# A change to a kernel

A Trainium2 kernel in Tile. Each change is traced through the code before it is run; then its result is given, and at the end why.

## The inputs

From the reference program:

~~~python
D_MODEL = 1024
BATCH = 1
SEQ = 1024
DEPTH = 2
N_MIXERS = 2
N_A_LAYERS = (DEPTH + 1) // 2
N_B_LAYERS = DEPTH // 2
RMS_EPS = 1e-6
LRU_WIDTH = D_MODEL
LRU_HEADS = 4
LRU_BLOCK = LRU_WIDTH // LRU_HEADS
CONV_WIDTH = 4
LRU_C = 8.0
RWKV_HEAD = 64
RWKV_HEADS = D_MODEL // RWKV_HEAD
DECAY_LORA = 64
AAA_LORA = 64
GATE_LORA = 128
RWKV_GN_EPS = 64e-5
MEM_LEN = 256
MEM_HEADS = 4
MEM_HEAD_DIM = D_MODEL // MEM_HEADS
D_FF = 4 * D_MODEL
kernel_name = "hybrid_rglru_rwkv7_memxattn"
~~~

The reference program's inputs, by name, type and shape:

~~~text
x: float32 [1, 1024, 1024]
mem: float32 [1, 256, 1024]
ln_gains: float32 [2, 6, 1024]
mem_norm: float32 [1024]
a_conv_w: float32 [1, 4, 1024]
a_conv_b: float32 [1, 1024]
a_w_in: float32 [1, 1024, 2048]
a_b_in: float32 [1, 2048]
a_gate_w: float32 [1, 2, 4, 256, 256]
a_gate_b: float32 [1, 2, 4, 256]
a_lambda: float32 [1, 1024]
a_w_out: float32 [1, 1024, 1024]
a_b_out: float32 [1, 1024]
b_mu: float32 [1, 6, 1024]
b_w_rkv: float32 [1, 3, 1024, 1024]
b_w0: float32 [1, 1024]
b_w1: float32 [1, 1024, 64]
b_w2: float32 [1, 64, 1024]
b_a0: float32 [1, 1024]
b_a1: float32 [1, 1024, 64]
b_a2: float32 [1, 64, 1024]
b_g1: float32 [1, 1024, 128]
b_g2: float32 [1, 128, 1024]
b_k_k: float32 [1, 1024]
b_k_a: float32 [1, 1024]
b_r_k: float32 [1, 16, 64]
b_gn_g: float32 [1, 1024]
b_gn_b: float32 [1, 1024]
b_w_o: float32 [1, 1024, 1024]
c_w_q: float32 [2, 1024, 1024]
c_w_kv: float32 [2, 1024, 2048]
c_w_o: float32 [2, 1024, 1024]
m_w_up: float32 [2, 1024, 4096]
m_w_down: float32 [2, 4096, 1024]
~~~

## The kernel

This version passes the check below. Parts that the changes do not touch are left out, as marked.

~~~python
from contextlib import ExitStack
import concourse.bass as bass
import concourse.tile as tile
from concourse import mybir
from concourse.masks import make_identity
F32 = mybir.dt.float32
F32R = mybir.dt.float32r
AF = mybir.ActivationFunctionType
ALU = mybir.AluOpType
AX = mybir.AxisListType
# ... lines 11 to 22 stand in the diff
class Nothing:
    def __getattr__(self, name):
        return self
    def __getitem__(self, key):
        return self
    def __call__(self, *a, **k):
        return self
    def __iter__(self):
        return iter([self, self])
class Net:
    def __init__(self, ctx, tc, I, plan=None):
# ... lines 34 to 40 stand in the diff
        self.n = 0
        if self.rec:
            self.tc = self.nc = self.ctx = Nothing()
            ctx = tc = Nothing()
        else:
            self.tc, self.nc, self.ctx = tc, tc.nc, ctx
        self.cpool = ctx.enter_context(tc.tile_pool(name="cp", bufs=1))
        self.up = ctx.enter_context(tc.tile_pool(name="up", bufs=1))
        self.zp = ctx.enter_context(tc.tile_pool(name="zp", bufs=1))
        self.sp = ctx.enter_context(tc.tile_pool(name="sp", bufs=24))
        self.pstack = None
        self.psum_layout(4, 0)
# ... lines 53 to 59 left out
        self.mem = [self.unit() for _ in range(2)]
        for i, t in enumerate(self.mem):
# ... lines 62 to 71 left out
    def unit(self, dt=F32, tag="u"):
        return self.up.tile([128, 1024], dt, name=self.nm(tag), tag=tag, bufs=BUFS[tag])
    def half_big(self, shape, dt=F32):
        return self.zp.tile([128] + shape, dt, name=self.nm("z"), tag="z", bufs=2)
    def big(self, shape=(8, 512)):
        return [self.half_big(list(shape)) for _ in range(2)]
    def small(self, n=4):
        return self.sp.tile([128, 4], F32, name=self.nm("s"), tag="s")[:, :n]
    def psum_layout(self, two, one):
        if self.rec:
            self.pp = self.pq = Nothing()
            return
        if self.pstack is not None:
            self.pstack.close()
        self.pstack = self.ctx.enter_context(ExitStack())
        pool = lambda n, b: self.pstack.enter_context(self.tc.tile_pool(name=self.nm(n), bufs=b, space=PSUM))
        self.pp = pool("pp", two) if two else None
        self.pq = pool("pq", one) if one else None
    def psum(self):
        return self.pp.tile([128, 1024], F32, name=self.nm("p"), tag="p")
    def bank(self):
        return self.pq.tile([128, 512], F32, name=self.nm("q"), tag="q")
    def dram(self, shape, dt=F32):
        n = self.nm("d")
        return self.dp.tile(shape, dt, name=n, tag=n)
    def cols(self):
        nc, I = self.nc, self.I
        self.col_rows = rows = []
# ... lines 100 to 102 left out
        def add(name, ap, n):
            nonlocal pos
            rows.append((ap.rearrange("a (k p) -> (a k) p", p=128), pos, n * 8))
            self.coli[name] = pos
            pos += n * 8
# ... lines 108 to 123 left out
    def cols_fill(self, queue, upto):
# ... lines 125 to 132 left out
        p = self.part()
# ... lines 134 to 144 left out
        return t
    def split(self, src, h=None, l=None, view=None, eng=None):
        h = self.unit(F32R) if h is None else h
        l = self.unit(F32R) if l is None else l
        hv, lv = (h, l) if view is None else (view(h), view(l))
        self.nc.scalar.copy(hv, src)
        (eng or self.nc.vector).tensor_tensor(lv, src, hv, ALU.subtract)
        return h, l
    def load(self, desc):
# ... lines 154 to 168 stand in the diff
                f = (2 * desc[2] + i) * 128
                dma(t.rearrange("p (k f) -> p k f", f=128), w[:, f:f + 128].rearrange("(k p) f -> p k f", p=128))
            return two
        raw = self.unit()
        if kind == "f":
            dma(raw.rearrange("p (k f) -> p k f", f=128), w.rearrange("(k p) f -> p k f", p=128))
        elif kind == "k":
            n = 128 // len(w)
            for i, r in enumerate(w):
                dma(raw[i * n:i * n + n], r)
        elif kind == "g":
            for g in range(2):
                dma(raw[:, g * 512:g * 512 + 512].rearrange("p (k j) -> p k j", k=2),
                    w[g].rearrange("(k p) j -> p k j", p=128))
        elif kind == "v":
            dma(raw.rearrange("p (k f) -> p k f", f=256), w.rearrange("(k p) f -> p k f", p=128))
        return raw
# ... lines 186 to 192 stand in the diff
        while self.within(i, self.loaded, self.depth + self.ahead):
            self.raws[self.loaded] = self.load(self.plan[self.loaded])
            self.loaded += 1
            self.advance(i)
# ... lines 197 to 203 stand in the diff
            raw = self.raws.pop(j)
            kind = self.plan[j][0]
# ... lines 206 to 220 stand in the diff
        return self.take(("k", rows if isinstance(rows, list) else [rows]))
    def mm3(self, o, a, b, first, last, **kw):
        ah, al = a
        bh, bl = b
        mm = self.nc.tensor.matmul
        mm(o, ah, bh, start=first, stop=False, **kw)
        mm(o, ah, bl, start=False, stop=False, **kw)
        mm(o, al, bh, start=False, stop=last, **kw)
    def rstd(self, src, junk, n=D, eps=EPS, ss=None):
        nc = self.nc
        if ss is None:
            ss = self.small(1)
            nc.scalar.activation(junk, src, AF.Square, accum_out=ss)
# ... lines 234 to 243 left out
    def half(self, n=512, tiles=None):
        m = 1024 // n
        c = KT // m
        tiles = [self.unit(F32R) for _ in range(2 * c)] if tiles is None else tiles
        h, l = tiles[:c], tiles[c:]
        at = lambda t, k: t[k // m][:, (k % m) * n:(k % m) * n + n]
        return [(at(h, k), at(l, k)) for k in range(KT)]
    def transpose_in(self, xs, g, raw=None, dst=None):
        nc = self.nc
        n = 128 * len(xs)
# ... lines 254 to 261 stand in the diff
            h, l = dst[k]
            nc.scalar.activation(h, o, AF.Copy, scale=gc)
            if raw is not None:
                nc.scalar.activation(raw(k), o, AF.Copy, scale=gc)
                nc.gpsimd.tensor_tensor(l, raw(k), h, ALU.subtract)
            else:
                nc.vector.scalar_tensor_tensor(l, o, gc, h, ALU.mult, ALU.subtract)
        return dst
    def combine_in(self, xs, hf, g, B):
        nc = self.nc
        raw = B.setdefault("raw", {})
# ... lines 273 to 281 stand in the diff
        def parts(name, ts, big=False):
            if big:
                z = self.half_big([4, 1024], F32R)
                st = [z[:, i, :] for i in range(4)]
            else:
                st = [self.unit(F32R) for _ in range(4)]
            for i, t in enumerate(ts):
                self.split(t, st[i], st[2 + i])
            at = lambda o, k: st[o + k // 2][:, (k % 2) * 512:(k % 2) * 512 + 512]
            B[name] = [(at(0, k), at(2, k)) for k in range(4)]
        r = lambda h, j: [raw[h, 2 * j + i] for i in range(2)]
        if hf == 0:
            parts("b11", r(0, 0), True)
            parts("b21", r(0, 1), True)
            return
        b11, b21, b12, b22 = r(0, 0), r(0, 1), r(1, 0), r(1, 1)
        for i in range(2):
            nc.vector.tensor_sub(b11[i], b12[i], b11[i])
            nc.gpsimd.tensor_tensor(b12[i], b22[i], b12[i], ALU.subtract)
        t1, t3 = b11, b12
        parts("t1", t1)
        t2 = [self.unit() for _ in range(2)]
        for i in range(2):
            nc.vector.tensor_sub(t2[i], b22[i], t1[i])
            nc.gpsimd.tensor_tensor(b21[i], b21[i], t2[i], ALU.subtract)
        parts("t2", t2)
        parts("t3", t3)
        parts("b22", b22)
        parts("t4", b21)
        del B["raw"]
    def combine_w(self, two, first):
        nc = self.nc
        f0, f1 = two
        a, b = slice(0, 512), slice(512, 1024)
        s, t = self.unit(), self.unit()
        sub = lambda o, x, y: nc.gpsimd.tensor_tensor(o, x, y, ALU.subtract)
        nc.gpsimd.tensor_tensor(s[:, a], f1[:, a], f1[:, b], ALU.add)
        sub(s[:, b], s[:, a], f0[:, a])
        sub(t[:, a], f0[:, a], f1[:, a])
        sub(t[:, b], f0[:, b], s[:, b])
        sh, sl = self.split(s)
        th, tl = self.split(t)
        u = self.unit(F32R)
        self.split(f1[:, b], u[:, a], u[:, b])
        h, l = first
# ... lines 327 to 350 stand in the diff
            ks = slice(k * 128, k * 128 + 128)
            self.mm3(o, (h[:, ks], l[:, ks]), b[k], first and k == 0, last and k == 3, skip_group_check=True)
    def cphase(self, w, n, B, func, evac, ahead=2):
        nc = self.nc
        a, b = slice(0, 512), slice(512, 1024)
        st = {}
# ... lines 357 to 363 stand in the diff
            self.product(z, (h[:, b], l[:, b]), B["b21"], True, True)
            nc.vector.tensor_add(c0[:, a], c0[:, a], z)
            st[i] = x, c0, c1, two, first
        def finish(i):
            x, c0, c1, two, first = st[i]
            st[i] = x, [], c0, c1, self.combine_w(two, first)
        def p6(x, y, c0, c1, A):
# ... lines 371 to 377 stand in the diff
            self.product(x, A["s3"], B["t3"], False, False)
            nc.vector.tensor_add(c1[:, b], c1[:, b], x)
        def p3(x, y, c0, c1, A):
            self.product(y[0], A["s4"], B["b22"], False, True)
            nc.vector.tensor_add(c0[:, b], c0[:, b], y[0])
        def p4(x, y, c0, c1, A):
            self.product(x, A["a22"], B["t4"], False, True)
            nc.scalar.activation(c1[:, a], x, func)
        def end(i):
            c0, c1 = st.pop(i)[2:4]
            nc.scalar.activation(c0, c0, func)
            nc.scalar.activation(c1[:, b], c1[:, b], func)
            behind.append(evac(i, c0, c1))
        behind = []
# ... lines 392 to 414 stand in the diff
            ws = [self.wf(w, f) for f in pair]
            ps = [self.psum() for _ in pair]
            for hf in range(2):
                for (wh, wl), p in zip(ws, ps):
                    for k in range(KT):
                        ks = slice(k * 128, k * 128 + 128)
                        s = slice(hf * 512, hf * 512 + 512)
                        self.mm3(p[:, s], (wh[:, ks], wl[:, ks]), x[hf][k],
                                 k == 0, k == KT - 1)
                        if hf and self.between:
                            self.between.pop(0)()
                self.catch_up()
            for f, p in zip(pair, ps):
                evac(f, p)
    def tile_of(self, z):
        return lambda tt: z[tt // 4][:, :, (tt % 4) * 128:(tt % 4) * 128 + 128]
    def tphase(self, rows, z, post):
        zs = {}
        def zsplit(tt):
            if tt < 8:
                zs[tt] = self.split(z(tt), view=lambda t: t.rearrange("p (k t) -> p k t", t=128))
        zsplit(0)
        ws = [self.wk(r) for r in rows]
        zsplit(1)
        for tt in range(8):
            zsplit(tt + 2)
            zh, zl = zs.pop(tt)
            p = self.psum()
            for k in range(KT):
                ks = slice(k * 128, k * 128 + 128)
                wh, wl = ws[k]
                for n in range(2):
                    s = slice(n * 512, n * 512 + 512)
                    self.mm3(p[:, s], (zh[:, ks], zl[:, ks]), (wh[:, s], wl[:, s]), k == 0, k == KT - 1)
            post(tt, p)
    def catch_up(self):
        while self.later:
            self.later.pop(0)()
    def tail(self, grow, xsrc, xdst, nextg, raw=None, last=False, combine=False):
        nc = self.nc
# ... lines 455 to 460 stand in the diff
            xt.append(self.transpose_in(xs, nextg, None if raw is None else (lambda k: raw[hf][:, k, :])))
        todo, held = {}, {}
        def fetch(tt):
            if tt < 8 and tt not in held:
                held[tt] = self.unit()
                nc.sync.dma_start(held[tt], xsrc[tt * 128:tt * 128 + 128, :])
        def first(tt, src, ss):
            o = self.unit()
            r = self.rstd(src, o, ss=ss)
            for n in range(1 + FETCH[last]):
                fetch(tt + n)
            x = held[tt]
            def second():
                if last and tt >= HALVES:
                    for n in range(2):
                        s = slice(n * 512, n * 512 + 512)
                        y = self.unit()
                        nc.vector.scalar_tensor_tensor(y[:, s], src[:, s], r, gb[:, s], ALU.mult, ALU.mult)
                        nc.vector.tensor_add(y[:, s], y[:, s], x[:, s])
                        (nc.sync, nc.scalar)[n].dma_start(xdst[tt * 128:tt * 128 + 128, s], y[:, s])
                    return
                nc.vector.scalar_tensor_tensor(o, src, r, gb, ALU.mult, ALU.mult)
                nc.vector.tensor_add(x, o, x)
                nc.sync.dma_start(xdst[tt * 128:tt * 128 + 128, :], x)
                if last:
                    return
                rn = self.rstd(x, o)
                def third():
                    nc.vector.tensor_scalar(o, x, rn, None, ALU.mult)
                    st["xs"].append(o)
                    if tt % 4 == 3:
                        self.later.append(lambda xs=st["xs"]: turn(xs, tt // 4))
                        st["xs"] = []
                todo[tt, 2] = third
            todo[tt, 1] = second
# ... lines 496 to 502 stand in the diff
    def head(self, x, g, raw=None, beside=(0, 0)):
        xt = []
        ts = [self.unit() for _ in range(8)]
        for i, t in enumerate(ts):
            self.nc.sync.dma_start(t, x[i * 128:i * 128 + 128, :])
        for hf in range(2):
            xs = [self.prenorm_tile(t) for t in ts[hf * 4:hf * 4 + 4]]
            self.memkv(0, beside[hf])
            xt.append(self.transpose_in(xs, g, None if raw is None else (lambda k: raw[hf][:, k, :])))
        return xt
    def lncol(self, layer, i):
        return self.coli["ln"] + (layer * 6 + i) * 8
# ... lines 515 to 529 left out
    def rglru(self, xt, post):
        nc, I = self.nc, self.I
# ... lines 532 to 536 left out
        def u_head(hd):
            def evac(f, p):
# ... lines 539 to 546 left out
                conv[k] = (c, *self.split(c))
            self.fphase(w_in, [8 + 2 * hd, 9 + 2 * hd], xt, evac)
        def g_head(hd):
            wh, wl = self.take(("g", I["a_gate_w"][0, :, hd]))
            for j in range(2):
                k = 2 * hd + j
                t = []
                for g in range(2):
                    p = self.psum()
                    for hf in range(2):
                        s = slice(hf * 512, hf * 512 + 512)
                        for i in range(2):
                            o = (g * 2 + i) * 256 + j * 128
                            _, ch, cl = conv[2 * hd + i]
                            self.mm3(p[:, s], (wh[:, o:o + 128], wl[:, o:o + 128]), (ch[:, s], cl[:, s]), i == 0, i == 1)
                    y = self.unit()
                    nc.scalar.activation(y, p, AF.Tanh, bias=self.gbh[:, g * 8 + k:g * 8 + k + 1], scale=0.5)
                    t.append(y)
                t1, t2 = t
# ... lines 566 to 568 left out
                nc.scalar.activation(q, t1, AF.Exp, bias=sn, scale=sn)
                nc.scalar.activation(t1, t1, AF.Tanh, bias=sc, scale=sc)
                a = self.unit()
                nc.vector.scalar_tensor_tensor(a, q, 1.0, t1, ALU.add, ALU.mult)
                nc.vector.tensor_scalar(a, a, -1.0, 1.0, ALU.mult, ALU.add)
                nc.scalar.activation(t1, t1, AF.Sqrt, scale=0.25)
                nc.vector.scalar_tensor_tensor(t1, q, 1.0, t1, ALU.add, ALU.mult)
                nc.vector.scalar_tensor_tensor(t1, t2, 1.0, t1, ALU.add, ALU.mult)
                nc.vector.tensor_mul(t1, t1, conv[k][0])
                h = self.unit()
                nc.vector.tensor_tensor_scan(h, a, t1, 0.0, ALU.mult, ALU.add)
                hs[k] = h
        ys = {}
        def y_tiles(fs):
# ... lines 583 to 586 left out
            self.fphase(w_in, fs, xt, evac)
# ... lines 588 to 601 left out
        def post_b(tt, p):
            t = self.unit()
            nc.vector.tensor_add(t, p, bb)
            post(tt, t)
        w = I["a_w_out"][0]
        self.tphase([w[k * 128:k * 128 + 128, :] for k in range(KT)], self.tile_of(z), post_b)
    def memory(self):
        nc, I = self.nc, self.I
        ts = self.mem
        self.mtd = self.dram([4, 128, 1024])
        self.kvd = [self.dram([8, 128, 512]) for _ in range(2)]
        self.kv_done = [0, 0]
        self.kv_store = None
        tiles = [self.unit(F32R) for _ in range(4)]
        self.mt = self.half(256, tiles)
        self.transpose_in([self.prenorm_tile(t) for t in ts], self.coli["mem_norm"], dst=self.mt)
        self.mt_tiles = tiles
    def memory_out(self):
        for i, t in enumerate(self.mt_tiles):
            self.pin(self.nc.sync.dma_start(self.mtd[i], t.bitcast(F32)))
    def memory_again(self):
        tiles = [self.unit(F32R) for _ in range(4)]
        for i, t in enumerate(tiles):
            self.nc.gpsimd.dma_start(t, self.mtd[i])
        self.mt = self.half(256, tiles)
    def memkv(self, layer, n):
        nc, w = self.nc, self.I["c_w_kv"][layer]
        for i in range(self.kv_done[layer], self.kv_done[layer] + n):
            p = self.part()
            for j in range(2):
                if i < 4:
                    f = 2 * i + j
                    wh, wl = self.wf(w, f)
                    for k in range(KT):
                        ks = slice(k * 128, k * 128 + 128)
                        self.mm3(p[:, j * 256:j * 256 + 256], (wh[:, ks], wl[:, ks]), self.mt[k], k == 0, k == KT - 1)
                else:
                    c = 1024 + (i - 4) * 256
                    wh, wl = self.take(("v", w[j * 512:j * 512 + 512, c:c + 256]))
                    for k in range(4):
                        ks = slice(k * 256, k * 256 + 256)
                        h, l = self.mt[j * 4 + k]
                        for m in range(2):
                            ms = slice(m * 128, m * 128 + 128)
                            self.mm3(p[:, m * 256:m * 256 + 256], (h[:, ms], l[:, ms]), (wh[:, ks], wl[:, ks]),
                                     j + k + m == 0, j == 1 and k == 3 and m == 1)
            t = self.unit()
            nc.scalar.copy(t[:, 0:512], p)
            self.kv_flush()
            self.kv_store = self.kvd[layer][i], t
        self.kv_done[layer] += n
    def kv_flush(self):
        if self.kv_store is not None:
# ... lines 655 to 657 left out
    def kv_load(self, layer):
        nc = self.nc
        kt, vt = [], []
        for q in range(2):
            t = self.unit()
            for e in range(2):
                nc.sync.dma_start(t[:, e * 512:e * 512 + 512], self.kvd[layer][2 * q + e])
            kt.append(t)
        for m in range(2):
            t = self.unit()
            nc.sync.dma_start(t.rearrange("p (b c) -> p b c", c=256),
                              self.kvd[layer][4:8, :, m * 256:m * 256 + 256].rearrange("b p c -> p b c"))
            vt.append(t)
        return kt, vt
    def xattn(self, layer, xt, post):
        nc, I = self.nc, self.I
        q = {}
        def evac(f, p):
            q[f] = self.split(p)
        if layer == 0:
            self.memkv(1, 8)
        self.kv_flush()
        kt, vt = self.kv_load(layer)
        self.fphase(I["c_w_q"][layer], list(range(8)), xt, evac)
        kt, vt = [[self.split(t) for t in x] for x in (kt, vt)]
        z = self.big()
        def scores(hd, hf):
            p = self.psum()
            for i in range(4):
                tt = hf * 4 + i
                ts = slice(tt * 128, tt * 128 + 128)
                for j in range(2):
# ... lines 690 to 693 left out
                    self.mm3(p[:, i * 256:i * 256 + 256], (qh[:, ts], ql[:, ts]), (kh[:, ks], kl[:, ks]), j == 0, j == 1)
# ... lines 695 to 699 left out
            for i in range(4):
                s = slice(i * 256, i * 256 + 256)
                nc.scalar.activation(e[:, s], p[:, s], AF.Exp, bias=mx[:, i:i + 1], scale=1.0 / 16.0, accum_out=sm[:, i:i + 1])
# ... lines 703 to 707 left out
        def flip(e):
            p = self.psum()
# ... lines 710 to 713 left out
            return self.split(p)
        def values(hd, hf, pt):
            ph, pl = pt
            p = self.psum()
            for j in range(2):
                c = slice(hd * 256 + j * 128, hd * 256 + j * 128 + 128)
                for mt in range(2):
                    s = slice(mt * 512, mt * 512 + 512)
                    vh, vl = vt[mt]
                    self.mm3(p[:, j * 512:j * 512 + 512], (vh[:, c], vl[:, c]), (ph[:, s], pl[:, s]), mt == 0, mt == 1)
            nc.scalar.copy(z[hf][:, 2 * hd:2 * hd + 2, :], p.rearrange("p (j t) -> p j t", t=512))
        steps = [(hd, hf) for hd in range(4) for hf in range(2)]
        es, pts = {}, {}
        for i in range(len(steps) + 2):
            if i < len(steps):
                es[i] = scores(*steps[i])
            if 1 <= i <= len(steps):
                pts[i - 1] = flip(es.pop(i - 1))
            if i >= 2:
                values(*steps[i - 2], pts.pop(i - 2))
        w = I["c_w_o"][layer]
        self.tphase([w[k * 128:k * 128 + 128, :] for k in range(KT)], self.tile_of(z), post)
# ... lines 736 to 816 stand in the diff
POST = lambda nc: nc.vector
LC = 0.5 * 0.6065306597126334
def rwkv_consts(self):
    nc = self.nc
    c = self.const
    self.omu = c([128, 48], "omu")
    nc.vector.tensor_scalar(self.omu, self.colv("mu", 48), -1.0, 1.0, ALU.mult, ALU.add)
    self.w0h = c([128, 8], "w0h")
    nc.vector.tensor_scalar(self.w0h, self.colv("w0"), 0.5, None, ALU.mult)
# ... lines 826 to 853 left out
def rwkv_make_mix(self, X, i, hf):
    nc = self.nc
    out = []
    for j in range(KT // 2):
# ... lines 858 to 865 left out
        h, l = self.split(m)
        out += [(h[:, s], l[:, s]) for s in (slice(0, 512), slice(512, 1024))]
    return out
def rwkv_lora_weights(self, parts):
    nc = self.nc
    raw = self.unit()
# ... lines 872 to 874 left out
    for w, mu, n in parts:
# ... lines 876 to 882 left out
    return [self.split(t) for t in (prev, now)]
def rwkv_early(self):
    rwkv_consts(self)
    I = self.I
    return rwkv_lora_weights(self, [(I["b_w1"][0], 1, 64), (I["b_a1"][0], 4, 64)])
def rwkv(self, X, xt, lw_wa, post):
    nc, I = self.nc, self.I
    mm = nc.tensor.matmul
    hgd = self.dram([128, 1024])
    Vd = self.dram([1024, 2, 512])
    XTd = self.dram([128, 8, 1024])
    G1d, G2d = (self.dram([128, 8, 1024]) for _ in range(2))
    Pd = self.dram([1024, 1024])
    MVd, STd = (self.dram([128, 8, 2, 1024]) for _ in range(2))
    Mod = self.dram([8, 2, 32, 16, 32])
    Ld = self.dram([4, 2, 2, 2, 16, 32, 32])
    Xd = self.dram([4, 2, 2, 2, 16, 32, 32])
    Xnd = self.dram([8, 2, 16, 32, 32])
    self.psum_layout(2, 4)
    lw_g = rwkv_lora_weights(self, [(I["b_g1"][0], 5, 128)])
    maps = [(lw_wa, self.unit(), self.unit()), (lw_g, self.unit(), self.unit())]
    raw = self.unit()
    nc.sync.dma_start(raw[0:64, :], I["b_w2"][0])
    nc.sync.dma_start(raw[64:128, :], I["b_a2"][0])
    wa2 = self.split(raw)
    xk = []
    for hf in range(2):
        o = hf * 512
        for lw, sh, hid in maps:
            ps = [self.bank() for _ in range(2)]
            for (wh, wl), p in zip(lw, ps):
                for k in range(KT):
                    ks = slice(k * 128, k * 128 + 128)
                    self.mm3(p, (wh[:, ks], wl[:, ks]), xt[hf][k], k == 0, k == KT - 1)
            nc.scalar.copy(sh[:, o:o + 512], ps[0])
            nc.vector.tensor_add(hid[:, o + 1:o + 512], ps[1][:, 1:], sh[:, o:o + 511])
            if hf:
                nc.vector.tensor_add(hid[:, 512:513], ps[1][:, 0:1], sh[:, 511:512])
            else:
                nc.vector.tensor_copy(hid[:, 0:1], ps[1][:, 0:1])
        if hf:
            h = maps[0][2]
            nc.scalar.activation(h[0:64, :], h[0:64, :], AF.Tanh)
            hwa = self.split(h)
        self.catch_up()
        xk.append(rwkv_make_mix(self, X, 2, hf))
# ... lines 929 to 938 left out
    def decay(f):
        cs = slice(f * 128, f * 128 + 128)
        c1 = lambda t: t[:, f:f + 1]
        lw, a = self.unit(), self.unit()
        for t, r, b in ((lw, slice(0, 64), self.w0h), (a, slice(64, 128), self.a0h)):
            for hf in range(2):
                s = slice(hf * 512, hf * 512 + 512)
                p = self.bank()
                self.mm3(p, (wa2[0][r, cs], wa2[1][r, cs]), (hwa[0][r, s], hwa[1][r, s]), True, True)
                nc.scalar.activation(t[:, s], p, AF.Tanh, bias=c1(b), scale=0.5)
# ... lines 949 to 958 left out
    def prep(f, pk):
        cs = slice(f * 128, f * 128 + 128)
        c1 = lambda t: t[:, f:f + 1]
# ... lines 962 to 965 left out
        nc.vector.tensor_scalar(kp, a, self.col("k_a", f), c1(self.kam), ALU.mult, ALU.add)
        nc.vector.tensor_mul(kp, kp, pk)
        sq = self.unit()
        nc.scalar.activation(sq, kk, AF.Square)
        nc.vector.tensor_mul(a, a, kk)
        at = kk
        nc.vector.scalar_tensor_tensor(ch(at)[:, :, 1:], ch(kk)[:, :, 1:], -1.0, ch(P)[:, :, :63], ALU.mult, ALU.mult)
        nc.vector.tensor_scalar(at[:, ::64], kk[:, ::64], -1.0, None, ALU.mult)
        nc.sync.dma_start(MVd[:, f, 0, :], at)
# ... lines 975 to 979 left out
        st_k[f] = sq, a, at
    def sums(f):
        ps = sm[f] = self.bank()
        for tt in range(8):
            self.between.append(lambda tt=tt: mm(ps[:, tt * 2:tt * 2 + 2], st_k[f][0][:, tt * 128:tt * 128 + 128], self.ind,
                                                 start=True, stop=True))
    def gram(f):
        sq, a, at = st_k.pop(f)
        ps = sm.pop(f)
        d2 = self.sp.tile([128, 16], F32, name=self.nm("d2"), tag="d2", bufs=3)
        nc.vector.tensor_scalar(d2.rearrange("p (h t) -> p h t", h=2), ps[:, 0:16].rearrange("p (t h) -> p h t", h=2), 1e-24, None, ALU.max)
# ... lines 991 to 997 left out
        for e in range(2):
            pg = self.bank()
            for c in range(8):
                s = slice(c * 64, c * 64 + 64)
                sc = slice(e * 512 + c * 64, e * 512 + c * 64 + 64)
                for h in range(2):
                    rs = slice(h * 64, h * 64 + 64)
                    mm(pg[rs, s], a[rs, sc], at[rs, sc], start=True, stop=True)
# ... lines 1006 to 1013 left out
    def solve(q):
        L, xt_, tmp = (self.unit() for _ in range(3))
# ... lines 1016 to 1045 left out
    def merge(q):
        for f in (2 * q, 2 * q + 1):
# ... lines 1048 to 1051 left out
            ps = self.bank()
            for c in range(16):
                s = slice(c * 32, c * 32 + 32)
                for h in range(2):
                    mm(ps[r1[h], s], XN[r0[h], 512 + c * 32:544 + c * 32], XN[r0[h], s], start=True, stop=True, tile_position=(h * 64, h * 64 + 32))
            for h in range(2):
                nc.scalar.copy(XN[r1[h], 512:1024], ps[r1[h], :])
            ps = self.bank()
            for c in range(16):
                s = slice(c * 32, c * 32 + 32)
                for h in range(2):
                    mm(ps[r0[h], s], XN[r1[h], 512 + c * 32:544 + c * 32], xc[r1[h], c, 32:64],
                       start=True, stop=True, tile_position=(h * 64 + 32, h * 64))
            for h in range(2):
                nc.scalar.copy(xc[r0[h], :, 32:64], ps[r0[h], :].rearrange("p (c t) -> p c t", t=32))
            nc.sync.dma_start(XTd[:, f, :], XT)
    def aside(step):
        for fn, steps in ((solve_store, ST), (merge, ME), (merge_load, ML), (solve, SO)):
            if step in steps:
                fn(steps.index(step))
    self.depth, self.ahead = DA
    xr, xv = [], []
    for f in range(8):
        decay(f)
        if f == 7:
            self.later.append(lambda: xr.append(rwkv_make_mix(self, X, 0, 0)))
# ... lines 1078 to 1083 left out
    xr.append(rwkv_make_mix(self, X, 0, 1))
# ... lines 1085 to 1092 left out
    for fs in turns:
        for f in fs:
            early(f)
        if len(fs) > 1:
            self.later.append(lambda: xv.append(rwkv_make_mix(self, X, 3, 0)))
# ... lines 1098 to 1103 left out
    xv.append(rwkv_make_mix(self, X, 3, 1))
    lowr = self.half_big([4, 1024], F32R)
    raw = self.unit()
    nc.sync.dma_start(raw, hgd)
    hg = self.split(raw, lowr[:, 0, :], lowr[:, 1, :])
    raw = self.unit()
    nc.sync.dma_start(raw, I["b_g2"][0])
    g2 = self.split(raw, lowr[:, 2, :], lowr[:, 3, :])
    vk = []
    def evac_v(f, p):
        cs = slice(f * 128, f * 128 + 128)
        vt = self.unit()
        nc.scalar.copy(vt, p)
        pr, kp = ld.pop(f)
        nc.vector.scalar_tensor_tensor(pr, pr, self.col("r_k", f), kp, ALU.mult, ALU.mult)
        if f % 2 == 0:
            vk[:] = [self.unit() for _ in range(2)]
        for e in range(2):
            pt = self.bank()
            for i in range(4):
                tt = e * 4 + i
                nc.tensor.transpose(pt[:, i * 128:i * 128 + 128], vt[:, tt * 128:tt * 128 + 128], self.ident)
            nc.scalar.copy(vk[e].rearrange("p (t h g i) -> p t h g i", h=2, g=2, i=64)[:, :, :, f % 2, :],
# ... lines 1127 to 1132 left out
        for e in range(2):
            s = slice(e * 512, e * 512 + 512)
            bp = self.bank()
            mm(bp, self.ones, pr[:, s], start=True, stop=True)
            nc.vector.tensor_mul(vt[:, s], vt[:, s], bp)
            gp = self.bank()
            self.mm3(gp, (g2[0][:, cs], g2[1][:, cs]), (hg[0][:, s], hg[1][:, s]), True, True)
            nc.scalar.activation(g1[:, s], gp, AF.Copy, scale=self.col("gn_g", f))
            nc.vector.scalar_tensor_tensor(vt[:, s], vt[:, s], self.col("gn_b", f), gp, ALU.add, ALU.mult)
        for src, dst in ((g1, G1d), (vt, G2d)):
            for h in range(2):
                nc.sync.dma_start(dst[(f % 2) * 64:(f % 2) * 64 + 64, (f // 2) * 2 + h, :], src[h * 64:h * 64 + 64, :])
    def early(f):
        cs = slice(f * 128, f * 128 + 128)
        ld[f] = [self.unit() for _ in range(2)]
# ... lines 1148 to 1153 left out
    def load(n):
# ... lines 1155 to 1157 left out
        if n < 2:
# ... lines 1159 to 1161 left out
            mvb.append(mv)
        mv = mvb[n % 2]
        sts = []
        for g in range(2):
            st = self.unit().rearrange("p (e q w t) -> p e q w t", e=2, q=4, w=2)
            for e in range(2):
                es = slice(n * 128 + e * 64, n * 128 + e * 64 + 64)
                nc.sync.dma_start(st[:, e], STd[:, 4 * g:4 * g + 4, :, es])
            sts.append(st)
# ... lines 1171 to 1176 left out
        for e in range(2):
            c, cs = 2 * n + e, slice(e * 64, e * 64 + 64)
            cst[c] = dict(st=[t[:, e] for t in sts], mv=mv[:, :, :, :, cs], xt=xu[:, :, cs],
                          pcs=pcs[:, e], pcc=self.pc[:, c * 8:c * 8 + 8].unsqueeze(2), gts=[])
    def load_late(n):
# ... lines 1182 to 1185 left out
        for e in range(2):
# ... lines 1187 to 1189 left out
            svs.append(svv(sv))
        gs = [self.unit().rearrange("p (k t) -> p k t", t=128) for _ in range(2)]
        for t, d in zip(gs, (G1d, G2d)):
# ... lines 1193 to 1195 left out
    def scan_scale(c):
# ... lines 1197 to 1201 left out
        for g in range(2):
            qs = slice(4 * g, 4 * g + 4)
            nc.gpsimd.tensor_tensor(scv[:, qs], s["st"][g], s["pcc"][:, qs].unsqueeze(3).broadcast_to([128, 4, 2, 64]), ALU.mult)
# ... lines 1205 to 1275 left out
    self.depth, self.ahead = 2, 3
# ... lines 1277 to 1279 left out
    for c in range(16):
# ... lines 1281 to 1287 left out
        W, U, S, wsb = [], [], [], []
# ... lines 1289 to 1342 left out
    rows = []
# ... lines 1344 to 1347 left out
def network(net, I, out):
# ... lines 1349 to 1354 left out
    xt = net.head(x[0], net.lncol(0, 0), beside=START[1:])
# ... lines 1356 to 1358 left out
    post, nxt = net.tail(g(0, 1), x[0], x[1], net.lncol(0, 2))
    net.rglru(xt, post)
    for l in range(2):
        if l == 1:
            xt = nxt
            post, nxt = net.tail(g(1, 1), x[3], x[4], net.lncol(1, 2))
            rwkv(net, raw, xt, early[0], post)
        post, xt = net.tail(g(l, 3), x[3 * l + 1], x[3 * l + 2], net.lncol(l, 4), combine=True)
        net.xattn(l, nxt, post)
        raw = []
        if l == 0:
            post, nxt = net.tail(g(0, 5), x[2], x[3], net.lncol(1, 0), raw=raw)
        else:
            post, nxt = net.tail(g(1, 5), x[5], x[6], None, last=True)
        net.mlp(l, xt, raw, post, (lambda: early.append(rwkv_early(net))) if l == 0 else None)
def kernel(**inputs):
# ... lines 1375 to 1378 left out
    arrays, I = {}, {}
    for name in inputs:
        a = np.ascontiguousarray(inputs[name])
        arrays["in_" + name] = a
        I[name] = nc.dram_tensor("in_" + name, a.shape, mybir.dt.from_np(a.dtype), kind="ExternalInput").ap()
# ... lines 1384 to 1391 left out
~~~

## The check

Each version is built for the chip and then run in the instruction-level simulator with its race detector on. The run must end, and the outputs must be finite and agree with the reference within bounds. A version can fail by a data race, a semaphore race, a deadlock, NaN or inf, wrong values, a read of memory that it has not written, or a refusal by the build. The simulator fills memory that was never written with NaN and refuses most reads of bytes that still belong to an earlier tile. Tile gives a tile its slot at its first write; tiles of one tag take their slots in the order in which the code first writes them, while other ready work may be reordered; a deadlock over slots is found when the kernel is built. The race detector takes semaphore waits and drains, with what follows from them, as order. Queue order serves between TensorE's matmuls and transposes, except in the row-tile case below; on another engine it does not order a compute instruction's write after an earlier compute instruction's read, whatever the distance. It also counts as data races, when nothing orders them, two engines on one PSUM bank and 32-partition quadrant, reads included; two matmuls from different row tiles of one tiling mode into one bank and quadrant; and two Pool instructions in which different Q7 cores both read or both write the same 16 partitions, the cores being counted from each operand's start partition. A wait on an engine's compute instruction covers its earlier compute instructions. Most reads of SBUF or PSUM bytes last written under another tensor's name are refused, padding included.

## Change 1, to the kernel above

~~~diff
--- before.py
+++ after.py
@@ -11,12 +11,15 @@
 PSUM = bass.MemoryType.PSUM
 DRAM = bass.MemoryType.DRAM
 BUFS = {"u": 45}
-LATE = 4
+LATE = 2
 FETCH = (0, 2)
 HALVES = 6
 START = (1, 2, 2)
 UP = (2, 2)
 DOWN = (2, 2)
+DSUMS = {"t1": ((0, 0), (0, 1), (0, 0)), "t2": ((0, 0), (1, 1), (0, 0)),
+         "t3": ((0, 1), (1, 1), (0, 1)), "t4": ((1, 0), (1, 0), (0, 0))}
+ROOM = {"w": 2, "d": 0}
 D = 1024
 KT = 8
 EPS = 1e-6
@@ -34,7 +37,7 @@
         self.rec = plan is None
         self.plan = [] if self.rec else plan
         self.taken = self.loaded = self.split_done = 0
-        self.raws, self.parts = {}, {}
+        self.raws, self.parts, self.rows = {}, {}, {}
         self.later, self.between = [], []
         self.depth, self.ahead = 2, 3
         self.I = I
@@ -154,15 +157,20 @@
         kind, w = desc[0], desc[1]
         dma = self.nc.sync.dma_start
         if kind == "d":
+            v = w.rearrange("(j e p) (n c) -> e n p j c", e=2, p=128, n=2)
+            raw = {}
+            for e, n in ((0, 0), (1, 0), (0, 1), (1, 1)):
+                raw[e, n] = [self.unit() for _ in range(2)]
+                for i, t in enumerate(raw[e, n]):
+                    dma(t.rearrange("p (j c) -> p j c", j=2), v[e, n, :, 2 * i:2 * i + 2, :])
+            return raw
+        if kind == "a":
             two = [self.unit() for _ in range(2)]
             for i, t in enumerate(two):
-                dma(t, w[i * 128:i * 128 + 128, :])
+                dma(t.rearrange("p (j c) -> p j c", j=2), self.spill[w][:, desc[2], 2 * i:2 * i + 2, :])
             return two
-        if kind == "a":
-            two = [self.unit()[:, 0:896] for _ in range(2)]
-            for j, t in enumerate(two):
-                dma(t.rearrange("p (q t) -> p q t", t=128), self.spill[w][:, j, :, desc[2]])
-            return two
+        if kind == "b":
+            return None
         if kind == "w":
             two = [self.unit() for _ in range(2)]
             for i, t in enumerate(two):
@@ -186,7 +194,7 @@
     def take(self, desc):
         if self.rec:
             self.plan.append(desc)
-            return Nothing() if desc[0] in "da" else (Nothing(), Nothing())
+            return Nothing() if desc[0] in "dab" else (Nothing(), Nothing())
         i = self.taken
         assert self.plan[i][0] == desc[0], (self.plan[i], desc)
         self.taken += 1
@@ -197,7 +205,7 @@
         self.advance(i)
         return self.parts.pop(i)
     def within(self, i, j, room):
-        return j < len(self.plan) and sum(1 + (e[0] in "wd") for e in self.plan[i + 1:j + 1]) <= room
+        return j < len(self.plan) and sum(ROOM.get(e[0], 1) for e in self.plan[i + 1:j + 1]) <= room
     def advance(self, i):
         while self.split_done < self.loaded and self.within(i, self.split_done, self.depth):
             j = self.split_done
@@ -206,15 +214,21 @@
             if kind == "w":
                 self.parts[j] = raw, self.split(raw[0])
             elif kind == "d":
-                self.parts[j] = self.combine_d(raw)
+                self.parts[j] = self.rows[self.plan[j][2]] = raw
             elif kind == "a":
-                hl = [[self.unit(F32R)[:, 0:896] for _ in range(2)] for _ in raw]
-                self.parts[j] = [self.split(t, *x) for t, x in zip(raw, hl)]
+                self.parts[j] = [self.split(t) for t in raw]
+            elif kind == "b":
+                self.parts[j] = self.combine_d(*self.plan[j][1:])
             else:
                 self.parts[j] = self.split(raw)
             self.split_done += 1
     def part(self):
         return self.bank() if self.pq is not None else self.psum()[:, 0:512]
+    def halves(self):
+        if self.pq is not None:
+            return [self.bank() for _ in range(2)]
+        p = self.psum()
+        return [p[:, 0:512], p[:, 512:1024]]
     def wf(self, w, f):
         return self.take(("f", w[:, f * 128:f * 128 + 128]))
     def wk(self, rows):
@@ -254,8 +268,8 @@
         dst = self.half(n) if dst is None else dst
         for k in range(KT):
             if k % 2 == 0:
-                p = self.psum()
-            o = p[:, (k % 2) * 512:(k % 2) * 512 + n]
+                p = self.halves()
+            o = p[k % 2][:, :n]
             for i, x in enumerate(xs):
                 nc.tensor.transpose(o[:, i * 128:i * 128 + 128], x[:, k * 128:k * 128 + 128], self.ident)
             gc = self.colt[:, g + k:g + k + 1]
@@ -273,9 +287,9 @@
         for k in range(KT):
             if k % 2 == 0:
                 t = raw[hf, k // 2] = self.unit()
-                pair = self.psum()
+                pair = self.halves()
             o = slice((k % 2) * 512, (k % 2) * 512 + 512)
-            p = pair[:, o]
+            p = pair[k % 2]
             for i, x in enumerate(xs):
                 nc.tensor.transpose(p[:, i * 128:i * 128 + 128], x[:, k * 128:k * 128 + 128], self.ident)
             nc.scalar.activation(t[:, o], p, AF.Copy, scale=self.colt[:, g + k:g + k + 1])
@@ -327,24 +341,14 @@
         return {"a11": (h[:, a], l[:, a]), "a12": (h[:, b], l[:, b]), "a22": (u[:, a], u[:, b]),
                 "s1": (sh[:, a], sl[:, a]), "s2": (sh[:, b], sl[:, b]),
                 "s3": (th[:, a], tl[:, a]), "s4": (th[:, b], tl[:, b])}
-    def combine_d(self, two):
-        nc = self.nc
-        f0, f1 = two
-        a, b = slice(0, 512), slice(512, 1024)
-        s, t = self.unit(), self.unit()
-        sub = lambda o, x, y: nc.gpsimd.tensor_tensor(o, x, y, ALU.subtract)
-        sub(s[:, a], f0[:, b], f0[:, a])
-        sub(s[:, b], f1[:, b], s[:, a])
-        sub(t[:, a], f1[:, b], f0[:, b])
-        sub(t[:, b], f1[:, a], s[:, b])
-        u = self.unit(F32R)
-        self.split(f0[:, a], u[:, a], u[:, b])
-        wh, wl = self.split(f1)
-        sh, sl = self.split(s, eng=nc.gpsimd)
-        th, tl = self.split(t, eng=nc.gpsimd)
-        return {"b11": (u[:, a], u[:, b]), "b21": (wh[:, a], wl[:, a]), "b22": (wh[:, b], wl[:, b]),
-                "t1": (sh[:, a], sl[:, a]), "t2": (sh[:, b], sl[:, b]),
-                "t3": (th[:, a], tl[:, a]), "t4": (th[:, b], tl[:, b])}
+    def combine_d(self, name, g):
+        f = self.rows[g]
+        if name in DSUMS:
+            o, x, y = DSUMS[name]
+            for i in range(2):
+                self.nc.gpsimd.tensor_tensor(f[o][i], f[x][i], f[y][i], ALU.subtract)
+            return [self.split(f[o][0]), self.split(f[o][1], eng=self.nc.gpsimd)]
+        return [self.split(t) for t in f[{"b11": (0, 0), "b21": (1, 0), "b22": (1, 1)}[name]]]
     def product(self, o, a, b, first, last):
         h, l = a
         for k in range(4):
@@ -357,7 +361,7 @@
         def begin(i):
             two, first = self.take(("w", w, i))
             h, l = first
-            x, z = [self.psum()[:, a] for _ in range(2)]
+            x, z = self.part(), self.part()
             c0, c1 = self.unit(), self.unit()
             self.product(x, (h[:, a], l[:, a]), B["b11"], True, False)
             nc.scalar.copy(c0[:, a], x)
@@ -371,7 +375,7 @@
             self.product(x, A["s2"], B["t2"], False, False)
             nc.scalar.copy(c0[:, b], x)
         def p5(x, y, c0, c1, A):
-            y.append(self.psum()[:, a])
+            y.append(self.part())
             self.product(y[0], A["s1"], B["t1"], True, False)
             nc.scalar.copy(c1[:, b], y[0])
         def p7(x, y, c0, c1, A):
@@ -392,23 +396,26 @@
         def rest():
             while behind:
                 behind.pop(0)()
-        for i in range(ahead):
-            begin(i)
-            finish(i)
-        self.catch_up()
-        for step in (p5, p6, p7, p3, p4):
-            for i in range(ahead):
-                step(*st[i])
-        for i in range(ahead):
-            end(i)
-        for i in range(ahead, n):
+        def together(two, mid=lambda: None):
+            for i in two:
+                begin(i)
+                finish(i)
+            mid()
+            for step in (p5, p6, p7, p3, p4):
+                for i in two:
+                    step(*st[i])
+            for i in two:
+                end(i)
+        together(range(ahead), self.catch_up)
+        for i in range(ahead, n - 2):
             begin(i)
             finish(i)
             rest()
             for step in (p6, p5, p7, p3, p4):
                 step(*st[i])
             end(i)
-        rest()
+        together(range(n - 2, n), rest)
+        return rest
     def fphase(self, w, fs, x, evac):
         for i in range(0, len(fs), 2):
             pair = fs[i:i + 2]
@@ -455,6 +462,7 @@
         gb = self.bcast(grow)
         st = {"xs": []}
         xt = {} if combine else []
+        mlp = last or raw is not None
         def turn(xs, hf):
             if combine:
                 return self.combine_in(xs, hf, nextg, xt)
@@ -496,7 +504,7 @@
         def post(tt, src, ss=None):
             self.catch_up()
             first(tt, src, ss)
-            for t, n in ((tt - 1, 1), (tt - 2, 2)) + (((7, 1), (6, 2), (7, 2)) if tt == 7 else ()):
+            for t, n in ((tt - 1, 1), (tt - 2, 2)) + (((tt, 1), (tt - 1, 2), (tt, 2)) if tt == 7 or mlp and tt == 3 else ()):
                 if (t, n) in todo:
                     todo.pop((t, n))()
         return post, xt
@@ -736,81 +744,81 @@
     def mlp(self, layer, xt, raw, post, late=None):
         nc, I = self.nc, self.I
         up, down = I["m_w_up"][layer], I["m_w_down"][layer]
-        self.spill = spill = [self.dram([128, 2, 7, 4, 128]) for _ in range(8)]
+        self.spill = spill = [self.dram([128, 7, 4, 512]) for _ in range(4)]
+        half = lambda t: t.rearrange("p (e c) -> p e c", e=2)
         def out(i, c0, c1):
+            to = spill[i // 4][:, :, i % 4, :]
             for c in (c0, c1):
                 nc.scalar.activation(c, c, AF.Square)
+            nc.sync.dma_start(to[:, 0], c0[:, 0:512])
+            nc.sync.dma_start(to[:, 1:3], half(c1))
             def sums():
-                r11, r21 = [c0.rearrange("p (q e t) -> p e q t", e=2, t=128)[:, e] for e in range(2)]
-                r12, r22 = [c1.rearrange("p (q e t) -> p e q t", e=2, t=128)[:, e] for e in range(2)]
-                st = [self.unit().rearrange("p (e q t) -> p e q t", e=2, t=128) for _ in range(2)]
-                s1, s2, s3, s4 = [t[:, e] for t in st for e in range(2)]
+                r11, r21 = [half(c0)[:, e] for e in range(2)]
+                r12, r22 = [half(c1)[:, e] for e in range(2)]
+                st = [self.unit() for _ in range(2)]
+                s1, s2, s3, s4 = [half(t)[:, e] for t in st for e in range(2)]
                 tt = nc.gpsimd.tensor_tensor
                 tt(s1, r21, r22, ALU.add)
                 tt(s2, s1, r11, ALU.subtract)
+                nc.gpsimd.dma_start(to[:, 3:5], half(st[0]))
                 tt(s3, r11, r21, ALU.subtract)
                 tt(s4, r12, s2, ALU.subtract)
-                g, j = i // 2, i % 2
-                both = lambda c: c.rearrange("p (q e t) -> p e q t", e=2, t=128)
-                put = lambda q, src: nc.sync.dma_start(spill[g][:, j, q], src)
-                put(0, r11)
-                for q, t in ((1, both(c1)), (3, st[0]), (5, st[1])):
-                    for e in range(2):
-                        put(q + e, t[:, e])
+                nc.gpsimd.dma_start(to[:, 5:7], half(st[1]))
             return sums
         self.depth, self.ahead = UP
-        self.cphase(up, 16, xt, AF.Relu, out)
+        self.psum_layout(0, 8)
+        rest = self.cphase(up, 16, xt, AF.Relu, out)
         self.depth, self.ahead = DOWN
         acc = self.big((4, 1024))
         raw += [t.rearrange("p t (k c) -> p (t k) c", c=512) for t in acc]
-        A = dict(p1=0, p2=1, p4=2, p5=3, p6=4, p7=5, p3=6)
-        B = dict(p1="b11", p2="b21", p4="t4", p5="t1", p6="t2", p7="t3", p3="b22")
-        W = lambda g, j: self.take(("d", down[(4 * g + 2 * j) * 128:(4 * g + 2 * j + 2) * 128, :]))
         left, right = slice(0, 512), slice(512, 1024)
-        nxt = [W(0, 0), W(0, 1)]
-        for g in range(8):
-            ws, nxt = nxt, []
+        steps = (("p1", 0, "b11", "x", True, False, ((0, left, True),)),
+                 ("p2", 1, "b21", "z", True, True, ((0, left, False),)),
+                 ("p5", 3, "t1", "y", True, False, ((1, right, True),)),
+                 ("p6", 4, "t2", "x", False, False, ((0, right, True),)),
+                 ("p3", 6, "b22", "y", False, True, ((0, right, False),)),
+                 ("p7", 5, "t3", "x", False, False, ((1, right, False),)),
+                 ("p4", 2, "t4", "x", False, True, ((1, left, True),)))
+        W = lambda g: self.take(("d", down[g * 1024:g * 1024 + 1024, :], g))
+        W(0)
+        for g in range(4):
             if late is not None and g == LATE:
                 late()
-            for p in range(4):
-                at = [acc[p // 2][:, (2 * p + e) % 4, :] for e in range(2)]
-                r = self.take(("a", g, p))
-                x, y, z = [self.psum()[:, left] for _ in range(3)]
-                def prod(o, n, first, last):
-                    q = slice(A[n] * 128, A[n] * 128 + 128)
-                    for j in range(2):
-                        self.mm3(o, [t[:, q] for t in r[j]], ws[j][B[n]], first and j == 0, last and j == 1, skip_group_check=True)
-                def add(o, src, new=False):
-                    if new and g == 0:
-                        nc.scalar.copy(o, src)
-                    else:
-                        nc.vector.tensor_add(o, o, src)
-                prod(x, "p1", True, False)
-                add(at[0][:, left], x, True)
-                prod(z, "p2", True, True)
-                add(at[0][:, left], z)
-                prod(y, "p5", True, False)
-                add(at[1][:, right], y, True)
-                prod(x, "p6", False, False)
-                add(at[0][:, right], x, True)
-                prod(y, "p3", False, True)
-                add(at[0][:, right], y)
-                prod(x, "p7", False, False)
-                add(at[1][:, right], x)
-                prod(x, "p4", False, True)
-                add(at[1][:, left], x, True)
-                if g < 7 and p in (1, 2):
-                    nxt.append(W(g + 1, p - 1))
-                if g == 7:
-                    post(2 * p, at[0])
-                    if layer == 1 and p == 3:
+            ps = {}
+            for n, (name, qa, qb, bank, begins, ends, to) in enumerate(steps):
+                if n == 5 and g < 3:
+                    W(g + 1)
+                A = self.take(("a", g, qa))
+                B = self.take(("b", qb, g))
+                for p in range(4):
+                    if begins:
+                        ps[bank, p] = self.bank()
+                    o = ps[bank, p]
+                    for j in range(4):
+                        at = slice((j % 2) * 512 + p * 128, (j % 2) * 512 + p * 128 + 128)
+                        bt = slice((j % 2) * 512, (j % 2) * 512 + 512)
+                        self.mm3(o, [t[:, at] for t in A[j // 2]], [t[:, bt] for t in B[j // 2]],
+                                 begins and j == 0, ends and j == 3, skip_group_check=True)
+                    for e, s, new in to:
+                        to_ = acc[e][:, p, s]
+                        if new and g == 0:
+                            nc.scalar.copy(to_, o)
+                        else:
+                            nc.vector.tensor_add(to_, to_, o)
+                    if g == 3 and name == "p3":
+                        post(p, acc[0][:, p, :])
+                    if g == 3 and name == "p7" and layer == 1 and p == 3:
                         sq = [self.small(1) for _ in range(2)]
-                        for s, o in zip((right, left), sq):
-                            nc.scalar.activation(self.unit()[:, s], at[1][:, s], AF.Square, accum_out=o)
-                        nc.gpsimd.tensor_tensor(sq[0], sq[0], sq[1], ALU.add)
-                        post(7, at[1], sq[0])
-                    else:
-                        post(2 * p + 1, at[1])
+                        nc.scalar.activation(self.unit()[:, right], acc[1][:, 3, right], AF.Square, accum_out=sq[0])
+                    if g == 3 and name == "p4":
+                        if layer == 1 and p == 3:
+                            nc.scalar.activation(self.unit()[:, left], acc[1][:, 3, left], AF.Square, accum_out=sq[1])
+                            nc.gpsimd.tensor_tensor(sq[0], sq[0], sq[1], ALU.add)
+                            post(7, acc[1][:, 3, :], sq[0])
+                        else:
+                            post(4 + p, acc[1][:, p, :])
+                if g == 0 and n == 1:
+                    rest()
 SO, ST, ML, ME = (2, 5, 7, 10), (6, 7, 8, 11), (10, 9, 11, 14), (12, 10, 13, 16)
 DA = (2, 1)
 LD = 6
~~~

### Trace

1. The hunks, in order.
- Constants: `LATE` 4→2, `DSUMS` in-place table, `ROOM`.
- `self.rows` added.
- `load`: "d" fills 8 "u" tiles, "a" 2 tiles from `spill`, "b" none.
- `take`, `within`, `advance`: "b" calls `combine_d`; "d" costs 0 room.
- `halves`, `transpose_in`, `combine_in`: two banks when `pq` exists.
- `combine_d`: in-place GpSimd subtracts, then `split`.
- `cphase`: `part()` for x, z, y; last two blocks paired; `rest` returned uncalled.
- `tail`: extra flush at `tt == 3`.
- `mlp`: `spill` reshaped to [128,7,4,512], `psum_layout(0, 8)`, new down loop on tag "q", `rest()` moved into it.

2. PSUM layout. After `psum_layout(0, 8)`, `pp` is None. Does a `psum()` call follow? `post` reaches `transpose_in`, which now uses `halves`. `memkv` and `cols_fill` use `part`. `rwkv` opens with `psum_layout(2, 4)`, restoring `pp` before its `fphase` calls. Eight [128,512] fp32 tiles at 2 KiB fill the 8 banks. `rwkv_lora_weights` lines 872 to 882 and the scan's layout calls are left out.

3. Bank counts. `together`: x and z for two blocks, then y: z is released after its add, so 6 at most. Down loop: p1 opens 4 x banks, held to p4. p2 opens 4 z banks, each freed by its `tensor_add`. p5 opens 4 y banks, freed at p3. The peak is 8. `turn` for hf 0 is queued at `post(3)` in p3 by the new flush, and runs in `catch_up` of `post(4)` during p4, when the y banks are free. `turn` for hf 1 runs after the x banks end. No slot cycle on "q". The flush pops (2,1),(1,2),(3,1),(2,2),(3,2), so each third follows its second. Each group owns a whole bank, so no `start=True` clears the bits of another group.

4. Algebra. Blocks of `down`: `raw[e, n]`, row (j·2+e)·128+p; b11=(0,0), b12=(0,1), b21=(1,0), b22=(1,1). t1: (0,0)=b12−b11. t2: (0,0)=b22−t1. t3: (0,1)=b22−b12. t4: (1,0)=b21−t2. Steps run b11, b21, t1, t2, b22, t3, t4. The split of b11 precedes its overwrite in program order, and t2 is still in (0,0) at t4. Spill index: 0=r11, 1=r12, 2=r22, 3=s1, 4=s2, 5=s3, 6=s4, matching qa 0,1,3,4,6,5,2 and the old dictionary. Block i holds features (2i, 2i+1)·128, so `i // 4` = g and `i % 4` = j agree with the rows of `down`. `acc[e][:, p]` is token tile 4e+p, as `post(p)` and `post(4 + p)` expect. At g = 0 each quarter's first touch carries `new=True`. Values close, provided the data is in `spill` when loaded.

5. Who writes `spill[g]` before each "a" load? `out` stores indices 0 to 2 at once; indices 3 to 6 come from `sums`, deferred in `behind`. Loop i = 2..13: `rest()` in trip i runs sums of i−1, and trip 2 runs those of 0 and 1. `together(range(14, 16), rest)` runs sums 13 as `mid`. Sums 14 and 15 remain, and they write `spill[3][:, 3:7, 2:4, :]`. They are traced at `if g == 0 and n == 1: rest()`.

6. Prefetch position. The plan after the "w" entries is d0, then per g: a, b ×5, d(g+1), a, b ×2. Room is depth+ahead = 4 entries. At take w14 the window is w15 (2), d0 (0), a(0,0) (1), b (1): `spill[0]` is loaded, and blocks 0 to 3 were stored long before. At g = 0, n = 1 the window reaches only a(0,3), b, a(0,4), b, still in `spill[0]`. The first load of `spill[3]` is traced near g = 2, n = 5, after `rest()`. `spill` tiles come from `self.dram`, and Tile tracks read-after-write through tile history, so the loads wait on the stores. This suspicion is closed by the `rest()` line.

7. Does "b" find `self.rows[g]`? `advance` goes in plan order, and d(g) precedes b(b11, g), so the row is set. The recording pass stores `qb, g`; `self.spill[w]` is read at load time, after `mlp` assigns it. Could layer 1's d0 replace `rows[0]` early? Only in plan order, after all of layer 0's "b" entries.

8. Slots on tag "u", 45. Early prefetch inside `cphase`: at take w12 or w13 d0 enters, since w14, w15 sum to 4 and d costs 0; take w13 is the first. That adds 8 tiles. Live at `begin(15)`/`finish(15)`:
- B: t1, t2, t3, b22, t4 at 4 each = 20 (b11, b21 on "z").
- c0, c1 of 13, 14, 15 = 6; sums 13 is traced after `finish(15)`.
- A of 14: first h, l, sh, sl, th, tl, u = 7; A of 15: 7.
- d0: 8.

The sum is 48 before prefetches.

9. Can some of the 48 be released by work that needs no new slot? c0, c1 of 13 are read by sums 13, which allocates two `st` tiles later in write order than A15's tiles, so they stay. A14 is read by p5…p4. Its h, l serve only `begin` ("a11", "a12"), so they free early; the same holds for 15. Corrected: A14 = 5, A15 = 5, total 44.

10. Prefetches at those takes. Take w14 loads a(0,0), 2 raw; its split needs room ≤ 2: w15+d0 = 2 fits, a makes 3, so unsplit. Take w15 loads up to a(0,0), b, a(0,1), b: 2 more raw. It splits a(0,0) into 4 tiles, freeing 2 raw, and b11 into 4 tiles. These 8 splits plus 2 raw of a(0,1) are consumed only in the down loop. They are first written at take w15, before c0, c1 of 15 and `combine_w(15)`.

11. Recount when `combine_w(15)` writes: B 20, d0 8, down splits 8, a(0,1) raw 2, c13 2, c14 2, A14 5 = 47. The B tiles are all read again by block 15's steps: t1 by p5(15), which needs A15. d0 is read again by the later `combine_d` calls, whose splits write later "u" tiles, and the down operands by products whose banks come after block 15's in tag "q". `acc` waits for its two "z" slots, held by b11 and b21 until `begin(15)` finishes; `begin(15)` needs h, l of w15 (written earlier, 2 more) and c0 of 15.

12. What can free? Block 14's steps can run ahead and free A14 (5), and once `out(14)` stores, c14 waits on its sums. That leaves 42 plus w15's raw pair and split (4) = 46, before c0 of 15 is written. The count of 42 includes the last prefetch writes, and c0(15) comes after them in write order. B, d0, prefetches, c13, c14 and w15's four tiles all depend on tiles later in "u" order or on `begin(15)`. Is `begin(15)`'s b11 release possible without c0? Its products need only banks, so the "z" slots free, `acc` can be written and p1 of the down loop could consume a(0,0) and b11, freeing 8. TensorE order is chosen by the scheduler, so this escape exists: 46 − 8 = 38. Those splits must themselves be written first: 20+8+2+2+4 = 36, plus raw a(0,0), a(0,1) 4 = 40, plus 8 splits less 2 freed raw: the peak is 44 to 46.

13. After that escape p1 holds 4 banks, block 15 needs c0, c1, s, t and five splits: 38 + 2 + up to 7 − released w15 tiles, again 43 to 45. `gb` from `bcast` is live as well; its tag lies in left-out lines. The second raw of a(0,0) frees only after its two splits, leaving a peak near 45 with A14 fully drained; A14's p3 needs y and x banks only.

14. Weighing. Layout, algebra and spill order close. The certain pressure is tag "u": program-order demand exceeds 45 around `begin(15)`, and fits only if the scheduler runs block 14 and down step p1 well ahead, with no margin. A slot deadlock at build is the forecast; a pass needs that reordering to succeed.

Verdict before the run: it deadlocks (chance of passing: 35 in 100).

### Result

The version deadlocked.

~~~text
DeadlockException: Deadlock detected!
Tile u1122_7352 (needed by I-7354, InstTensorCopy from kernel.py::153) is waiting for a slot of tag 'u' of pool 'up' (bufs=45); all of that tag's slots are held by u1073_7130, u1074_7131, u1077_7138, u1078_7139, u1079_7142, u1080_7143, u1081_7146, u1082_7147, u1083_7150, u1084_7151, u1087_7156, u1088_7157, u1105_7291, u1111_7329, u1112_7330, u1113_7333, u1114_7336, u1115_7337, u1116_7340, u1117_7341, u1118_7344, u1119_7345, u1120_7348, u1121_7349, u801_5271, u849_5447, u850_5448, u851_5449, u852_5450, u855_5461, u856_5462, u857_5463, u858_5464, u859_5469, u860_5470, u861_5471, u862_5472, u863_ [cut]
If the tiles on a line above must be live at the same time, raise bufs= for their tag or give some of them another tag.
  line 1395, in kernel: with tile.TileContext(nc, schedule_with_timeline_sim=True) as tc:
~~~

## Trying a fix

Steps 10 and 14 found it: u1122_7352 is the third split tile of b11, written at take w15; u1077 to u1084 are d0, u1114 to u1121 other prefetches (list cut). A `d` must cost more than the four-entry window, holding these until `W(0)`.

~~~diff
--- before.py
+++ after.py
@@ -20,5 +20,5 @@
 DSUMS = {"t1": ((0, 0), (0, 1), (0, 0)), "t2": ((0, 0), (1, 1), (0, 0)),
          "t3": ((0, 1), (1, 1), (0, 1)), "t4": ((1, 0), (1, 0), (0, 0))}
-ROOM = {"w": 2, "d": 0}
+ROOM = {"w": 2, "d": 5}
 D = 1024
 KT = 8
~~~

No take of a `w` entry now reaches d0; 20 B tiles, likely one `gb`, c tiles, w15 and both A sets peak near 37 of 45. A cost of 4 would admit d0 and fill all 45. Inside the down loop d(g+1) loads at its own `W`; two row groups, operand splits and the `late` tiles stay near 35. The slots of group 3's posts, near 38, and faults hidden behind the deadlock are the remaining risk. Chance of passing: 72 in 100.

The patched version passed the check.

The pass shows that holding d0 back cures the deadlock; the patched version was not run on a chip. "Must cost more than the four-entry window" is too strong: the limit is four units of cost, and by count 4 would also fit, though it was not run. Given up are the early loads of d0 and of the entries after it under the last up blocks and, inside the down loop, the loads of d(g+1) and of the entries after it before its `W`. `gb` was a guess. The counts near 35 and 38 rest in part on left-out lines, among them 872 to 882 and the body of `bcast`.

## Why change 1 failed

One tag's tiles take slots in the order of their first writes, so a prefetch written at take 15 must fit beside every tile that only later-written "u" tiles can free. Before the change a "d" entry cost 2 and loaded 2 tiles, and each block after the first `ahead` finished its steps before the next `begin`. The change made the entry free, with 8 tiles, and paired blocks 14 and 15.

On a chip. The build stops while the instructions are being ordered, so no program exists and nothing reaches a chip.

The trace in hindsight. Steps 10 and 11 decided it: take w15's prefetch splits precede block 15's `c0`.

Step 11's "= 47" omits w15's four tiles and u801, and counts c1 of block 14 before its first write; corrected, it is 51 with all four b11 splits. Step 8's "c0, c1 of 13, 14, 15 = 6" makes the same slip: c1 of 14 and of 15 are first written in p5, after `finish(15)`. Step 9's total of 44 inherits it.

Step 12's escape, "p1 of the down loop could consume a(0,0) and b11, freeing 8", is false: p1's banks come after block 15's in tag "q", and p5(15) needs A15, whose tiles are written later in "u" order. Its "free A14 (5)" is false too: without c1 of block 14 only sh and sl can go. Its "peak is 44 to 46" is 47 after the possible drains. Steps 13 and 14 ("43 to 45", "fits only if the scheduler runs...") inherit this, and step 13's "A14's p3 needs y and x banks only" is false, since p3 waits on the copy into c1 of block 14. The deadlock was certain by count.

Steps 2 and 13 leaned on left-out lines. The patched version keeps the PSUM, algebra and spill code of steps 2 to 5 and 7; only the look-ahead of step 6 is shorter.

To carry over. When a change enlarges what a prefetch entry allocates, lowers its cost in the look-ahead window, or keeps other tiles of its tag live longer, count the live tiles of the shared tag, in write order, at each `take` whose window reaches that entry. A tile counts as freeable only if its readers need, directly or through other work, no tile written later under that tag.
